# A change to a kernel

A Trainium2 kernel in raw Bass. Each change is traced through the code before it is run; then its result is given, and at the end why.

## The inputs

From the reference program:

~~~python
D_MODEL = 1024
BATCH = 1
SEQ = 2048
DEPTH = 1
CHUNK = 64
N_META = 16
D_MIX = 2 * D_MODEL
SB_WIDTH = D_MIX // 2
SB_HEAD_DIM = 64
SB_HEADS = SB_WIDTH // SB_HEAD_DIM
SB_QBLOCK = 128
SSD_WIDTH = D_MIX - SB_WIDTH
SSD_HEAD_DIM = 64
SSD_HEADS = SSD_WIDTH // SSD_HEAD_DIM
SSD_GROUPS = 2
SSD_HEADS_PER_GROUP = SSD_HEADS // SSD_GROUPS
SSD_STATE = 128
SSD_CONV = 4
SSD_XBC = SSD_WIDTH + 2 * SSD_GROUPS * SSD_STATE
IN_WIDTHS = (SB_WIDTH, SB_WIDTH, SB_WIDTH, SB_WIDTH, SSD_WIDTH, SSD_XBC, SSD_HEADS)
D_IN = sum(IN_WIDTHS)
EPS = 1e-5
DT_MIN = 1e-3
DT_MAX = 1e-1
kernel_name = "hybrid_stickbreak_ssd_block"
_drawn_inputs = setup_inputs
def setup_inputs(seed: int = 0) -> dict:
    key = jax.random.key(seed)
    ks = jax.random.split(key, 13)
    nrm = jax.random.normal
    x = nrm(ks[0], (BATCH, SEQ, D_MODEL), jnp.float32)
    meta_tokens = nrm(ks[1], (N_META, D_MODEL), jnp.float32)
    norm_w = 1.0 + 0.02 * nrm(ks[2], (DEPTH, D_MODEL), jnp.float32)
    w_in = nrm(ks[3], (DEPTH, D_MODEL, D_IN), jnp.float32) * D_MODEL ** -0.5
    conv_w = nrm(ks[4], (DEPTH, SSD_CONV, SSD_XBC), jnp.float32) * SSD_CONV ** -0.5
    conv_b = 0.02 * nrm(ks[5], (DEPTH, SSD_XBC), jnp.float32)
    dt0 = jnp.exp(jax.random.uniform(ks[6], (DEPTH, SSD_HEADS), jnp.float32,
                                     minval=math.log(DT_MIN), maxval=math.log(DT_MAX)))
    dt_bias = dt0 + jnp.log(-jnp.expm1(-dt0))
    a_log = jnp.log(jax.random.uniform(ks[7], (DEPTH, SSD_HEADS), jnp.float32, minval=1.0, maxval=16.0))
    d_skip = 1.0 + 0.1 * nrm(ks[8], (DEPTH, SSD_HEADS), jnp.float32)
    sb_norm_w = 1.0 + 0.02 * nrm(ks[9], (DEPTH, SB_WIDTH), jnp.float32)
    ssd_norm_w = 1.0 + 0.02 * nrm(ks[10], (DEPTH, SSD_WIDTH), jnp.float32)
    w_out = nrm(ks[11], (DEPTH, D_MIX, D_MODEL), jnp.float32) * D_MIX ** -0.5
    final_norm_w = 1.0 + 0.02 * nrm(ks[12], (D_MODEL,), jnp.float32)
    return {"x": x, "meta_tokens": meta_tokens, "norm_w": norm_w, "w_in": w_in,
            "conv_w": conv_w, "conv_b": conv_b, "dt_bias": dt_bias, "a_log": a_log,
            "d_skip": d_skip, "sb_norm_w": sb_norm_w, "ssd_norm_w": ssd_norm_w,
            "w_out": w_out, "final_norm_w": final_norm_w}
def setup_inputs(seed=0):
    import zlib
    import numpy as np
    out = dict(_drawn_inputs(seed))
    spreads = {}
    factors = {'meta_tokens': 2.964,
     'conv_b': 3.799,
     'sb_norm_w': 5.717,
     'ssd_norm_w': 5.745,
     'final_norm_w': 2.892}
    for name, (base, spread) in spreads.items():
        noise = np.random.default_rng([zlib.crc32(name.encode()), seed]).standard_normal(out[name].shape)
        drawn = base * np.exp(spread * noise) if base else spread * noise
        out[name] = jnp.asarray(drawn.astype(out[name].dtype))
    for name, factor in factors.items():
        out[name] = (out[name] * factor).astype(out[name].dtype)
    return out
~~~

## The kernel

This version passes the check below. Parts that the changes do not touch are left out, as marked.

~~~python
from contextlib import ExitStack
import concourse.bass as bass
from concourse import mybir
ALU = mybir.AluOpType
ACT = mybir.ActivationFunctionType
F32 = mybir.dt.float32
F32R = mybir.dt.float32r
BF16 = mybir.dt.bfloat16
P = 128
D = 1024
KB = D // P
SEQ = 2048
META = 16
T = META + SEQ
NT = SEQ // P
W = 512
NW = SEQ // W
HEAD = 64
HEADS = 16
PAIRS = HEADS // 2
STATE = 128
GROUPS = 2
HPG = HEADS // GROUPS
CONV = 4
XBC = D + 2 * GROUPS * STATE
XB = XBC // P
EPS = 1e-5
START = 4
MB = 2 * KB
Q_SCALE = HEAD ** -0.5
NEVER = -(2.0 ** 100)
class Memory:
# ... lines 33 to 38 left out
        for n, sem in enumerate(self.semaphores):
# ... lines 40 to 44 left out
    def sbuf(self, name, shape, dt=F32):
        return self.ctx.enter_context(self.nc.sbuf_tensor(name, shape, dt))
    def psum(self, name, shape, dt=F32):
        return self.ctx.enter_context(self.nc.psum_tensor(name, shape, dt))
    def sem(self, name):
        self.semaphores.append(self.nc.alloc_semaphore(name))
        return self.semaphores[-1]
    def sems(self, name, n):
        return [self.sem(f"{name}_{i}") for i in range(n)]
    def adopt(self, early):
        self.semaphores.extend(early.semaphores)
class Early:
    def __init__(self, nc, ctx):
        self.nc, self.ctx, self.semaphores = nc, ctx, []
    def sbuf(self, name, shape, dt=F32):
        return self.ctx.enter_context(self.nc.sbuf_tensor(name, shape, dt))
    def sem(self, name):
        self.semaphores.append(self.nc.alloc_semaphore(name))
        return self.semaphores[-1]
    def sems(self, name, n):
        return [self.sem(f"{name}_{i}") for i in range(n)]
def spread(column_block, n):
    return column_block.unsqueeze(2).to_broadcast([column_block.shape[0], column_block.shape[1], n])
class Front:
    def __init__(self, nc, ctx, norm_w, w_dt, dt_rows):
        self.norm_w, self.w_dt, self.dt_rows = norm_w, w_dt, dt_rows
        def sbuf(name, shape, dt=F32):
            return ctx.enter_context(nc.sbuf_tensor(name, shape, dt))
        self.half = sbuf("f_half", [P, 2, KB, W])
# ... lines 74 to 81 left out
def norm_start(nc, x, meta, front, dt_tok):
    with ExitStack() as ctx:
        m = Memory(nc, ctx)
        SLOTS = 4
        PTS = 3
# ... lines 87 to 192 left out
        def _(pe):
# ... lines 194 to 196 left out
            def turn(t):
# ... lines 198 to 201 left out
                for b in range(KB):
                    last = nc.tensor.transpose(pt[t % PTS][:, b, 0:n], xn[s][0:n, b * P:(b + 1) * P], ident[0:n, 0:n])
                last.then_inc(turned, 1)
            def dt_parts(t):
# ... lines 206 to 209 left out
                for k in range(KB):
                    j = k % 4
                    last = nc.tensor.matmul(pparts[32 * j:32 * (j + 1), 0:n], wd[:, k, :], target(t)[:, k, :],
# ... lines 213 to 227 left out
def front_stage(nc, x, w_pairs, conv_wb, front, dt_tok, scratch):
# ... lines 229 to 246 left out
    FRAMES = LEAD + META
# ... lines 248 to 292 left out
    def conv_steps():
        done, count = {}, 0
# ... lines 295 to 303 left out
    with ExitStack() as ctx:
        m_ = Memory(nc, ctx)
        half, meta_u, ident, fold, nw, power, wd = (front.half, front.meta_u, front.ident, front.fold, front.nw,
# ... lines 307 to 331 left out
        sums, left_hi, left_lo = m_.sem("f_sums"), m_.sem("f_left_hi"), m_.sem("f_left_lo")
# ... lines 333 to 449 left out
        def _(pe):
            BANKS = (bank_x, bank_z, bank_y, bank_x, bank_y, bank_z, bank_y)
# ... lines 452 to 460 left out
            def multiply(m):
# ... lines 462 to 479 left out
                for k in range(KH):
                    if first:
                        await_right_low(pe, p, i, k)
                    for lhs, rhs in ((hi, t_hi[i]), (hi, t_lo[i]), (lo, t_hi[i])):
                        last = nc.tensor.matmul(BANKS[i][:, :], lhs[:, k, :], rhs[:, k, :],
# ... lines 485 to 487 left out
            def side_parts(n):
# ... lines 489 to 496 left out
                for k in range(KB):
                    j = k % 4
                    if SIDE[n] == "meta":
                        last = nc.tensor.matmul(side[32 * j:32 * (j + 1), 0:2 * P], meta_u[:, k, :],
                                                wst[n % 2][:, k, :, :].rearrange("p b c -> p (b c)"),
                                                start=(k < 4), stop=(k >= 4), skip_group_check=True)
                    else:
                        last = nc.tensor.matmul(side[32 * j:32 * (j + 1), 0:P], wd[:, k, :],
# ... lines 505 to 507 left out
            def side_fold(n):
                pe.wait_ge(side_kept, START + SIDE_AT[n] + 1)
                if SIDE[n] == "norm":
                    last = nc.tensor.matmul(side[:, 2 * P:2 * P + HEADS], parts[:, 0:P], fold[:, :], start=True, stop=True)
                elif kind(n) == "v":
                    last = nc.tensor.matmul(side[0:META, 2 * P:4 * P], fold[:, :], parts[:, :], start=True, stop=True)
                else:
                    for b in range(2):
                        last = nc.tensor.matmul(side[:, 2 * P + b * META:2 * P + (b + 1) * META],
                                                parts[:, b * P:(b + 1) * P], fold[:, :], start=True, stop=True)
                last.then_inc(side_second, 1)
            def turn_x(n):
# ... lines 520 to 522 left out
                for b in range(KB):
                    last = nc.tensor.transpose(pt[:, b, :], row[1][:, FRAMES + b * P:FRAMES + (b + 1) * P], ident[:, :])
                last.then_inc(turned, 1)
            def turn_values(n, c):
# ... lines 527 to 537 left out
                for b in range(4):
                    last = nc.tensor.transpose(turn_v[:, b, :], raw[:, b * P:(b + 1) * P], ident[:, :])
# ... lines 540 to 565 left out
        def _(act):
# ... lines 567 to 582 left out
            def finish(n, c):
                name = kind(n)
                scale = Q_SCALE if name == "q" else 1.0
# ... lines 586 to 606 left out
                else:
                    await_out(act, n, c, "high")
                    high, low = out_tile(n, c, "high"), out_tile(n, c, "low")
                    if c == 0:
# ... lines 611 to 614 left out
                        nc.scalar.activation(high[:, lead:lead + W].bitcast(F32R), bank_x[:, :], ACT.Copy,
                                             scale=scale).then_inc(act_out, 1)
                    else:
                        act.wait_ge({3: c22_ready, 1: c12_ready, 2: c21_ready}[c], START + n + 1)
                        nc.scalar.activation(high[:, 0:lead + W].bitcast(F32R), low[:, 0:lead + W], ACT.Copy,
                                             scale=scale).then_inc(act_out, 1)
# ... lines 621 to 766 left out
        def _(dve):
# ... lines 768 to 785 left out
            def low(n, c):
                scale = Q_SCALE if kind(n) == "q" else 1.0
# ... lines 788 to 813 left out
            def tap_step(out, shifted, blk, tap):
# ... lines 815 to 817 left out
                else:
                    dve.wait_ge(conv_step, START + conv_count[0])
                    done = nc.vector.scalar_tensor_tensor(out=out, in0=shifted, scalar=taps[:, blk, tap:tap + 1],
# ... lines 821 to 860 left out
            def finish_side(n):
                dve.wait_ge(side_second, START + SIDE_AT[n] + 1)
                if SIDE[n] == "norm":
                    done = nc.vector.tensor_tensor(dt_tok[:, 1 + norm_tile(n), 0, :], side[:, 2 * P:2 * P + HEADS],
# ... lines 865 to 886 left out
            def softplus(step):
# ... lines 888 to 892 left out
                else:
# ... lines 894 to 898 left out
                    nc.vector.tensor_tensor(dta, dt, front.rate[:, :].unsqueeze(1).to_broadcast([P, NT + 1, HEADS]),
                                            ALU.mult).then_inc(dt_step, 1)
# ... lines 901 to 983 left out
def over_heads(columns, n):
    return columns.unsqueeze(2).to_broadcast([columns.shape[0], columns.shape[1], n])
class ScanEarly(Early):
    def __init__(self, nc, ctx, scratch, d_cols):
        super().__init__(nc, ctx)
        self.scratch, self.d_cols = scratch, d_cols
        self.upper, self.later = self.sbuf("s_upper", [P, P]), self.sbuf("s_later", [P, P])
        self.ones, self.ident = self.sbuf("s_ones", [P, P]), self.sbuf("s_ident", [P, P])
# ... lines 992 to 997 stand in the diff
        sp.dma_start(self.xc[s][:, :, :], self.scratch["xbc"][:, :, bass.ds(i * (2 * P) + (s * P + META), P)]
                     .rearrange("b p t -> p b t")).then_inc(self.xc_loaded[s], 16)
# ... lines 1000 to 1005 stand in the diff
        for s in range(2):
            self.load_zt(sp, s, 0)
        sp.dma_start(self.d_col[:, :], self.d_cols).then_inc(self.d_loaded, 16)
    def constants(self, pool):
        nc = self.nc
        for tile in (self.upper, self.later):
            nc.gpsimd.memset(tile[:, :], 1.0).then_inc(self.filled, 1)
        nc.gpsimd.memset(self.ident[:, :], 0.0).then_inc(self.filled, 1)
        nc.gpsimd.memset(self.ones[:, :], 1.0).then_inc(self.made, 1)
        pool.wait_ge(self.filled, 3)
        nc.gpsimd.affine_select(out=self.upper[:, :], in_=self.upper[:, :], compare_op=ALU.is_ge, fill=0.0, base=0,
                                pattern=[[1, P]], channel_multiplier=-1).then_inc(self.made, 1)
        nc.gpsimd.affine_select(out=self.later[:, :], in_=self.later[:, :], compare_op=ALU.is_gt, fill=0.0, base=0,
                                pattern=[[-1, P]], channel_multiplier=1).then_inc(self.made, 1)
        nc.gpsimd.affine_select(out=self.ident[:, :], in_=self.ident[:, :], compare_op=ALU.not_equal, fill=1.0,
                                base=0, pattern=[[-1, P]], channel_multiplier=1).then_inc(self.made, 1)
def scan_start(nc, scratch, dt_tok, state, scan, attention):
    with ExitStack() as ctx:
        m = Memory(nc, ctx)
        xc = m.sbuf("s0_xc", [P, KB + GROUPS, META])
        ident = m.sbuf("s0_ident", [P, P])
        ones, later = m.sbuf("s0_ones", [META, META]), m.sbuf("s0_later", [META, META])
        b_tok = m.sbuf("s0_b", [META, GROUPS, STATE])
        decay = m.sbuf("s0_decay", [META, HEADS])
        xdt, xde = m.sbuf("s0_xdt", [META, D]), m.sbuf("s0_xde", [META, D])
        px = m.psum("s0_px", [META, KB, P])
# ... lines 1032 to 1037 stand in the diff
        summed, state_ready = m.sem("s0_summed"), m.sem("s0_state_ready")
        m.start()
        block = ctx.enter_context(nc.Block())
        @block.sync
# ... lines 1042 to 1050 stand in the diff
            nc.gpsimd.affine_select(out=ident[:, :], in_=ident[:, :], compare_op=ALU.not_equal, fill=1.0,
# ... lines 1052 to 1061 stand in the diff
                nc.tensor.transpose(px[:, b, :], xc[:, b, :], ident[:, :])
            for g in range(GROUPS):
                nc.tensor.transpose(pb[:, g, :], xc[:, KB + g, :], ident[:, :])
            nc.tensor.matmul(pd[:, :], later[:, :], dt_tok[0:META, 0, 1, :], start=True, stop=True).then_inc(turned, 1)
            pe.wait_ge(b_ready, START + 1)
            pe.wait_ge(xde_ready, START + 1)
            for g in range(GROUPS):
                last = nc.tensor.matmul(ps[:, g, :], b_tok[:, g, :], xde[:, g * W:(g + 1) * W], start=True, stop=True)
# ... lines 1070 to 1080 stand in the diff
                                    over_heads(dt_tok[0:META, 0, 0, :], HEAD), ALU.mult).then_inc(xdt_ready, 1)
            dve.wait_ge(xdt_ready, START + 1)
            dve.wait_ge(decay_ready, START + 1)
            nc.vector.tensor_tensor(xde[:, :].rearrange("p (h c) -> p h c", h=HEADS),
                                    xdt[:, :].rearrange("p (h c) -> p h c", h=HEADS),
                                    over_heads(decay[:, :], HEAD), ALU.mult).then_inc(xde_ready, 1)
            dve.wait_ge(summed, START + 1)
            nc.vector.tensor_copy(state[:, :, :], ps[:, :, :]).then_inc(state_ready, 1)
def scan_stage(nc, scratch, dt_tok, state, scan, attention):
    with ExitStack() as ctx:
        m = Memory(nc, ctx)
        GB = KB // GROUPS
        m.adopt(scan)
# ... lines 1094 to 1102 stand in the diff
        xde = [m.sbuf(f"s_xde{g}", [P, W]) for g in range(GROUPS)]
        yo = [m.sbuf(f"s_yo{g}", [P, W]) for g in range(GROUPS)]
        ysum = [m.sbuf(f"s_ysum{g}", [P, W]) for g in range(GROUPS)]
        xd = [m.sbuf(f"s_xd{g}", [P, GB, P]) for g in range(GROUPS)]
        yt = [m.sbuf(f"s_yt{g}", [P, GB, P]) for g in range(GROUPS)]
# ... lines 1108 to 1122 stand in the diff
        y_turned, xd_ready, yt_ready, gated_ready = (per_unit(n) for n in ("y_turned", "xd_ready", "yt_ready", "gated_ready"))
        stored = m.sems("s_stored", GROUPS)
        m.start()
        block = ctx.enter_context(nc.Block())
# ... lines 1127 to 1136 stand in the diff
            def step(i, j):
                for ahead, do in stages:
                    shift, unit = (j + ahead) // EACH, (j + ahead) % EACH
                    at = i + shift if shift else i
                    if not isinstance(at, int) or 0 <= at <= LAST:
                        do(unit // GROUPS, unit % GROUPS, at)
            for j in range(-2, EACH):
                step(0, j)
            with eng.Fori(1, LAST) as i:
                for j in range(EACH):
                    step(i, j)
            for j in range(EACH + 1):
                step(LAST, j)
        @block.sync
        def _(sp):
            def store(s, g, i):
                sp.wait_ge(gated_ready[s][g], i + 1 + START)
                sp.dma_start(scratch["mixed"][KB + g * GB:KB + (g + 1) * GB, :, bass.ds(i * (2 * P) + s * P, P)]
# ... lines 1155 to 1160 stand in the diff
                        sp.wait_ge(xd_ready[s][1], i + 1 + START)
                        scan.load_xc(sp, s, i + 1)
                    store(s, 1, i)
                    if more:
                        scan.load_zt(sp, s, i + 1)
            with sp.Fori(0, PAIRS_OF_CHUNKS - 1) as i:
                step(i, True)
            attention.loads(sp)
            step(PAIRS_OF_CHUNKS - 1, False)
            for g in range(GROUPS):
                sp.wait_ge(stored[g], 16 * NT + START)
        @block.gpsimd
# ... lines 1173 to 1182 stand in the diff
                nc.gpsimd.tensor_tensor(xd[g][:, :, :], xc[s][:, g * GB:(g + 1) * GB, :],
                                        spread(d_col[:, g * GB:(g + 1) * GB], P), ALU.mult).then_inc(xd_ready[s][g], 1)
            def gate(s, g, i):
                pool.wait_ge(zt_loaded[s], i * 16 + 16 + START)
                pool.wait_ge(yt_ready[s][g], i + 1 + START)
# ... lines 1188 to 1194 stand in the diff
            def front(s, g, i):
                if g == 0:
                    pe.wait_ge(xc_loaded[s], i * 16 + 16 + START)
                    pe.wait_ge(b_ready[1 - s], i + s + START)
                    pe.wait_ge(cbm_ready[1 - s], i + s + START)
                    for q in range(GROUPS):
                        nc.tensor.transpose(pbc[:, q, :], xc[s][:, KB + q, :], ident[:, :])
                    for q in range(GROUPS):
# ... lines 1203 to 1225 stand in the diff
                    last = nc.tensor.transpose(pyd[:, b * P:(b + 1) * P], ysum[g][:, b * P:(b + 1) * P], ident[:, :])
                last.then_inc(y_turned[s][g], 1)
            def multiply(s, g, i):
                ps, pg, count = before(s, g, i)
                pe.wait_ge(state_ready[1 - s][g], i + s + START)
                pe.wait_ge(yo_ready[ps][pg], count + START)
                nc.tensor.matmul(pyo[:, :], xc[s][:, KB + GROUPS + g, :], state[:, g, :],
                                 start=True, stop=True).then_inc(off_done[s][g], 1)
                pe.wait_ge(b_ready[s], i + 1 + START)
                pe.wait_ge(xde_ready[s][g], i + 1 + START)
                pe.wait_ge(state_ready[ps][pg], count + START)
                nc.tensor.matmul(pst[:, :], b_tok[s][:, g, :], xde[g][:, :], start=True, stop=True).then_inc(st_done[s][g], 1)
                pe.wait_ge(m_ready[s][g], i + 1 + START)
                pe.wait_ge(yt_ready[ps][pg], count + START)
                for h in range(HPG):
                    last = nc.tensor.matmul(pyd[:, h * HEAD:(h + 1) * HEAD], mt[g][:, h, :],
                                            xdt[g][:, h * HEAD:(h + 1) * HEAD], start=True, stop=True)
                last.then_inc(diag_done[s][g], 1)
            pipeline(pe, (1, front), (-1, turn), (0, multiply))
        @block.scalar
        def _(act):
            def front(s, g, i):
                if g == 0:
# ... lines 1249 to 1268 stand in the diff
                    nc.vector.tensor_tensor(cbm[s][:, :, :], pbc[:, GROUPS:2 * GROUPS, :],
                                            upper[:, :].unsqueeze(1).to_broadcast([P, GROUPS, P]),
# ... lines 1271 to 1296 stand in the diff
            def sum_y(s, g, i):
                dve.wait_ge(diag_done[s][g], i + 1 + START)
                dve.wait_ge(yo_ready[s][g], i + 1 + START)
                dve.wait_ge(y_turned[1 - s][g], i + s + START)
                nc.vector.tensor_tensor(ysum[g][:, :], yo[g][:, :], pyd[:, :], ALU.add).then_inc(ysum_ready[s][g], 1)
            def add_skip(s, g, i):
                dve.wait_ge(y_turned[s][g], i + 1 + START)
                dve.wait_ge(xd_ready[s][g], i + 1 + START)
# ... lines 1305 to 1307 left out
            pipeline(dve, (1, inputs), (-1, add_skip), (0, states), (1, weights), (0, sum_y))
# ... lines 1309 to 1315 left out
class AttentionEarly(Early):
    def __init__(self, nc, ctx, scratch):
        super().__init__(nc, ctx)
        self.scratch = scratch
        def ring(name, n, shape, dt=F32):
            return [self.sbuf(f"a_{name}{r}", list(shape), dt) for r in range(n)]
        self.k_high, self.k_low = ring("k_high", 2, (P, T), F32R), ring("k_low", 2, (P, T), F32R)
        self.v = ring("v", 2, (P, NT + 1, P))
        self.q_high, self.q_low = ring("q_high", 2, (P, W), F32R), ring("q_low", 2, (P, W), F32R)
        self.gate = ring("gate", 2, (P, W))
# ... lines 1326 to 1328 left out
        self.zeroed, self.made = self.sem("a_zeroed"), self.sem("a_made")
        self.k_loaded = [self.sems(f"k_loaded{slot}", 2) for slot in range(2)]
        self.v_loaded = self.sems("v_loaded", 2)
        self.q_loaded, self.gate_loaded = self.sems("q_loaded", 2), self.sems("gate_loaded", 2)
    def load_keys(self, sp, pair, part):
        slot = pair % 2
        t0, t1 = ((0, W + META), (W + META, T))[part]
        for tile, name in ((self.k_high, "k_hi"), (self.k_low, "k_lo")):
            sp.dma_start(tile[slot][:, t0:t1].bitcast(F32),
                         self.scratch[name][pair, :, t0:t1]).then_inc(self.k_loaded[slot][part], 16)
    def load_values(self, sp, pair):
# ... lines 1340 to 1342 left out
        sp.dma_start(self.v[slot][0:META, NT, :],
                     self.scratch["v"][SEQ:T, pair * P:(pair + 1) * P]).then_inc(self.v_loaded[slot], 16)
    def load_queries(self, sp, ch):
        pair, c, r = ch // NW, ch % NW, ch % 2
        for tile, name in ((self.q_high, "q_hi"), (self.q_low, "q_lo")):
            sp.dma_start(tile[r][:, :].bitcast(F32),
                         self.scratch[name][pair, :, c * W:(c + 1) * W]).then_inc(self.q_loaded[r], 16)
    def load_gate(self, sp, ch):
        pair, c, r = ch // NW, ch % NW, ch % 2
        sp.dma_start(self.gate[r][:, :], self.scratch["gate"][pair, :, c * W:(c + 1) * W]).then_inc(self.gate_loaded[r], 16)
# ... lines 1353 to 1360 left out
    def constants(self, pool):
        nc = self.nc
        for tile in (self.ident, self.ident16, self.never):
            nc.gpsimd.memset(tile[:, :], 0.0).then_inc(self.zeroed, 1)
        pool.wait_ge(self.zeroed, 3)
        for tile in (self.ident, self.ident16):
            nc.gpsimd.affine_select(out=tile[:, :], in_=tile[:, :], compare_op=ALU.not_equal, fill=1.0, base=0,
                                    pattern=[[-1, P]], channel_multiplier=1).then_inc(self.made, 1)
        nc.gpsimd.affine_select(out=self.never[:, :], in_=self.never[:, :], compare_op=ALU.is_gt, fill=NEVER, base=0,
                                pattern=[[-1, P]], channel_multiplier=1).then_inc(self.made, 1)
def attention_stage(nc, scratch, early, late):
# ... lines 1372 to 1376 left out
    KEEPS, RS, AS, ATS = 3, 6, 10, 3
# ... lines 1378 to 1400 left out
    BY_REAL = [n for n in range(N) if not is_tail(n)]
# ... lines 1402 to 1407 left out
    GROUP = [group(n) for n in range(N)]
    def member(n, qi):
        first, count = GROUP[n]
# ... lines 1411 to 1426 left out
    with ExitStack() as ctx:
# ... lines 1428 to 1431 left out
        k_high, k_low, q_high, q_low, v, gate = early.k_high, early.k_low, early.q_high, early.q_low, early.v, early.gate
# ... lines 1433 to 1441 left out
        ones = m_.psum("a_ones", [P, W])
        filled, made, ones_ready = m_.sem("a_filled"), early.made, m_.sem("ones_ready")
# ... lines 1444 to 1486 left out
        def _(pe):
# ... lines 1488 to 1516 left out
            def turn_block(m):
                first, count = GROUP[m]
                _, j, first_q, rows = block_of(m)
                last = first + count - 1
# ... lines 1521 to 1562 left out
        def _(act):
            nc.scalar.preload_act_table_set("sigmoid_and_others")
            def sigmoids(n):
# ... lines 1566 to 1568 left out
                for tile, scale, done in ((keep, -1.0, keep_ready), (beta, 1.0, beta_ready)):
# ... lines 1570 to 1574 left out
                    nc.scalar.activation(tile[side(n) % KEEPS][:, :, lo:lo + tn], z[n % 2][:, :, 0:tn], ACT.Sigmoid,
                                         scale=scale).then_inc(done, 1)
# ... lines 1577 to 1584 left out
        def _(dve):
# ... lines 1586 to 1588 left out
            def scan(n, *heads):
# ... lines 1590 to 1623 left out
        def _(pool):
# ... lines 1625 to 1629 left out
            def weigh(n):
                r = REAL[n]
                tn = mult_width(n)
                if r >= AS:
                    first, count = GROUP[BY_REAL[r - AS]]
# ... lines 1635 to 1648 left out
        self.scratch, self.w_out = scratch, w_out
# ... lines 1650 to 1668 left out
def output_stage(nc, scratch, x, group_w, final_w, out, early):
    with ExitStack() as ctx:
# ... lines 1671 to 1683 left out
        ones, power = m.sbuf("o_ones", [P, 1]), m.sbuf("o_power", [P, 2])
# ... lines 1685 to 1691 left out
        made, gw_loaded, fw_loaded = m.sem("o_made"), m.sem("gw_loaded"), m.sem("fw_loaded")
# ... lines 1693 to 1709 left out
        def pipeline(eng, front, back, prepare=lambda k: None):
            front(0, 0)
            for k in range(MB):
                prepare(k)
                if k == KB:
                    front(1, 0)
            def body(i, more):
                if not (isinstance(i, int) and i == 0):
                    front(1, i)
                back(0, i)
                if more:
                    front(0, i + 1)
                back(1, i)
            body(0, True)
            with eng.Fori(1, LOOPS - 1) as i:
                body(i, True)
            body(LOOPS - 1, False)
# ... lines 1727 to 1771 left out
        def _(pe):
            pe.wait_ge(made, START + 2)
            def back(s, i):
                pe.wait_ge(var_ready[1 - s], i + s + START)
                for q in range(2):
                    pe.wait_ge(reduced[s][q], i + 1 + START)
                    last = nc.tensor.matmul(pss[:, q:q + 1], sq_sum[s][:, q, :], ones[:, :], start=True, stop=True)
                last.then_inc(ssq_ready[s], 1)
# ... lines 1780 to 1803 left out
        def _(act):
            def prepare(k):
                act.wait_ge(w_loaded[k % STAGES], 16 * (k // STAGES + 1) + START)
                nc.scalar.activation(w_hi[:, k, :], staging[k % STAGES][:, :], ACT.Copy).then_inc(w_high, 1)
            def front(s, i):
# ... lines 1809 to 1818 left out
                nc.scalar.activation(g_hi[s][:, :, :], g[s][:, :, :], ACT.Copy).then_inc(g_high[s], 1)
# ... lines 1820 to 1825 left out
        def _(dve):
# ... lines 1827 to 1831 left out
            def front(s, i):
# ... lines 1833 to 1838 left out
                nc.vector.tensor_tensor(g[s][:, :, :], g[s][:, :, :], spread(gw[:, :], P), ALU.mult).then_inc(weighed[s], 1)
# ... lines 1840 to 1842 left out
            def back(s, i):
                dve.wait_ge(ssq_ready[s], i + 1 + START)
                nc.vector.tensor_scalar(var[s][:, :], pss[:, :], 1.0 / D, EPS, ALU.mult, ALU.add).then_inc(var_ready[s], 1)
# ... lines 1846 to 1848 left out
                for n in range(NH):
                    cols = slice(n * W, (n + 1) * W)
                    dve.wait_ge(acc_ready[s][n][0], i + 1 + START)
                    nc.vector.scalar_tensor_tensor(out=y[s][:, cols], in0=acc[n][0][:, :], scalar=rstd[s][:, 0:1],
                                                   in1=h[s][:, cols], op0=ALU.mult, op1=ALU.add).then_inc(half_added[s][n], 1)
                    dve.wait_ge(half_added[s][n], i + 1 + START)
                    dve.wait_ge(acc_ready[s][n][1], i + 1 + START)
                    nc.vector.scalar_tensor_tensor(out=y[s][:, cols], in0=acc[n][1][:, :], scalar=rstd[s][:, 1:2],
                                                   in1=y[s][:, cols], op0=ALU.mult, op1=ALU.add).then_inc(added[s][n], 1)
                dve.wait_ge(f_ssq_ready[s], i + 1 + START)
                nc.vector.tensor_scalar(f_var[s][:, :], f_ssq[s][:, :], 1.0 / D, EPS, ALU.mult,
                                        ALU.add).then_inc(f_var_ready[s], 1)
                dve.wait_ge(f_rstd_ready[s], i + 1 + START)
                if isinstance(i, int) and i == 0 and s == 0:
                    dve.wait_ge(fw_loaded, START + 16)
                nc.vector.scalar_tensor_tensor(out=y[s][:, :], in0=y[s][:, :], scalar=f_rstd[s][:, :], in1=fw[:, :],
                                               op0=ALU.mult, op1=ALU.mult).then_inc(y_ready[s], 1)
# ... lines 1866 to 1872 stand in the diff
        with ExitStack() as of_front:
            front = Front(nc, of_front, norm_w, w_dt, dt_rows)
            norm_start(nc, x, meta, front, dt_tok)
            front_stage(nc, x, w_pairs, conv_wb, front, dt_tok, scratch)
        output = OutputEarly(nc, ctx, scratch, w_out)
        with ExitStack() as of_attention:
            attention = AttentionEarly(nc, of_attention, scratch)
            with ExitStack() as of_scan:
                scan = ScanEarly(nc, of_scan, scratch, d_cols)
                state = of_scan.enter_context(nc.sbuf_tensor("state", [P, GROUPS, W], F32))
                scan_start(nc, scratch, dt_tok, state, scan, attention)
                scan_stage(nc, scratch, dt_tok, state, scan, attention)
            attention_stage(nc, scratch, attention, output)
        output_stage(nc, scratch, x, group_w, final_w, out, output)
def kernel(x, meta_tokens, norm_w, w_in, conv_w, conv_b, dt_bias, a_log, d_skip, sb_norm_w, ssd_norm_w, w_out,
# ... lines 1888 to 1891 left out
    def rows(a, b):
        return np.asarray(a).reshape(b, P).T
    w = np.asarray(w_in)[0]
    edges = np.cumsum([0, D, D, D, D, D, XBC, HEADS])
    q, k, v, sb_gate, z, xbc, dt = (w[:, a:b] for a, b in zip(edges[:-1], edges[1:]))
# ... lines 1897 to 1900 left out
    arrays = {
# ... lines 1902 to 1904 left out
        "w_pairs": pairs(np.concatenate([blocks(a) for a in (k, q, sb_gate, z, xbc, v)])),
        "w_dt": np.concatenate([dt, np.zeros_like(dt)], axis=1).reshape(KB, P, 2 * HEADS).transpose(1, 0, 2),
        "conv_wb": np.concatenate([np.asarray(conv_w)[0], np.asarray(conv_b)]).T.reshape(XB, P, CONV + 1).transpose(1, 0, 2),
        "dt_rows": np.stack([np.asarray(dt_bias)[0], np.asarray(a_log)[0]]),
        "d_cols": rows(np.repeat(np.asarray(d_skip)[0], HEAD), KB),
# ... lines 1910 to 1921 left out
~~~

## The check

Each version is built for the chip and then run in the instruction-level simulator with its race detector on. The run must end, and the outputs must be finite and agree with the reference within bounds. A version can fail by a data race, a semaphore race, a deadlock, NaN or inf, wrong values, a read of memory that it has not written, or a refusal by the build. The simulator fills memory that was never written with NaN and refuses most reads of bytes that still belong to an earlier tile.

## Change 1, to the kernel above

~~~diff
--- before.py
+++ after.py
@@ -992,6 +992,10 @@
         self.d_col = self.sbuf("s_d_col", [P, KB])
         self.xc = [self.sbuf(f"s_xc{s}", [P, XB, P]) for s in range(2)]
         self.zt = [self.sbuf(f"s_zt{s}", [P, KB, P]) for s in range(2)]
+        self.sums = self.sbuf("s_sums", [P, 3, NT, HEADS])
+        self.minus = self.sbuf("s_minus", [P, NT, HEADS])
+        self.cum = [[self.sbuf(f"s_cum{s}{g}", [P, HPG, P]) for g in range(GROUPS)] for s in range(2)]
+        self.cum_loaded = [self.sems(f"s_cum_loaded{s}", GROUPS) for s in range(2)]
         self.d_loaded, self.filled, self.made = self.sem("d_loaded"), self.sem("s_filled"), self.sem("s_made")
         self.xc_loaded, self.zt_loaded = self.sems("xc_loaded", 2), self.sems("zt_loaded", 2)
     def load_xc(self, sp, s, i):
@@ -1000,6 +1004,9 @@
     def load_zt(self, sp, s, i):
         sp.dma_start(self.zt[s][:, :, :], self.scratch["gate"][KB:MB, :, bass.ds(i * (2 * P) + s * P, P)]
                      .rearrange("b p t -> p b t")).then_inc(self.zt_loaded[s], 16)
+    def load_cum(self, sp, s, g, i):
+        sp.dma_start(self.cum[s][g][:, :, :], self.scratch["cum"][bass.ds(i * 2 + s, 1), g * HPG:(g + 1) * HPG, :]
+                     .to_broadcast([P, HPG, P])).then_inc(self.cum_loaded[s][g], 16)
     def loads(self, sp):
         for s in range(2):
             self.load_xc(sp, s, 0)
@@ -1032,6 +1039,12 @@
         pb = m.psum("s0_pb", [META, GROUPS, P])
         pd = m.psum("s0_pd", [META, HEADS])
         ps = m.psum("s0_ps", [P, GROUPS, W])
+        psums = m.psum("s0_psums", [P, 4, NT * HEADS])
+        steps = m.sbuf("s0_steps", [P, NT, HEADS])
+        by_step = [m.sbuf(f"s0_by_step{b}", [P, P]) for b in range(2)]
+        steps_ready, cum_done, sums_done, cum_ready, cum_stored = (m.sem(f"s0_{n}") for n in (
+            "steps_ready", "cum_done", "sums_done", "cum_ready", "cum_stored"))
+        sums_ready = m.sem("s0_sums_ready")
         loaded, made, ready = m.sem("s0_loaded"), m.sem("s0_made"), m.sem("s0_ready")
         turned, decay_ready, b_ready, xdt_ready, xde_ready = (m.sem(f"s0_{n}") for n in (
             "turned", "decay_ready", "b_ready", "xdt_ready", "xde_ready"))
@@ -1042,9 +1055,18 @@
         def _(sp):
             sp.dma_start(xc[:, :, :], scratch["xbc"][0:KB + GROUPS, :, 0:META]
                          .rearrange("b p t -> p b t")).then_inc(loaded, 16)
+            sp.wait_ge(cum_ready, START + 2)
+            for b in range(2):
+                sp.dma_start(scratch["cum"][b * (NT // 2):(b + 1) * (NT // 2), :, :].rearrange("t h l -> (t h) l"),
+                             by_step[b][:, :]).then_inc(cum_stored, 16)
             scan.loads(sp)
+            sp.wait_ge(cum_stored, START + 32)
+            for s in range(2):
+                for g in range(GROUPS):
+                    scan.load_cum(sp, s, g, 0)
         @block.gpsimd
         def _(pool):
+            scan.constants(pool)
             nc.gpsimd.memset(ident[:, :], 0.0).then_inc(made, 1)
             nc.gpsimd.memset(ones[:, :], 1.0).then_inc(made, 1)
             pool.wait_ge(made, START + 2)
@@ -1052,10 +1074,20 @@
                                     base=0, pattern=[[-1, P]], channel_multiplier=1).then_inc(ready, 1)
             nc.gpsimd.affine_select(out=later[:, :], in_=ones[:, :], compare_op=ALU.is_gt, fill=0.0, base=0,
                                     pattern=[[-1, META]], channel_multiplier=1).then_inc(ready, 1)
-            scan.constants(pool)
             attention.constants(pool)
         @block.tensor
         def _(pe):
+            pe.wait_ge(scan.made, START + 4)
+            pe.wait_ge(steps_ready, START + 1)
+            for b in range(2):
+                last = nc.tensor.matmul(psums[:, 3, b * P:(b + 1) * P],
+                                        steps[:, b * (NT // 2):(b + 1) * (NT // 2), :].rearrange("p t h -> p (t h)"),
+                                        scan.upper[:, :], start=True, stop=True)
+            last.then_inc(cum_done, 1)
+            for q, lhs in enumerate((scan.upper, scan.later, scan.ones)):
+                last = nc.tensor.matmul(psums[:, q, :], lhs[:, :], steps[:, :, :].rearrange("p t h -> p (t h)"),
+                                        start=True, stop=True)
+            last.then_inc(sums_done, 1)
             pe.wait_ge(ready, START + 2)
             pe.wait_ge(loaded, START + 16)
             for b in range(KB):
@@ -1070,11 +1102,20 @@
             last.then_inc(summed, 1)
         @block.scalar
         def _(act):
+            act.wait_ge(cum_done, START + 1)
+            for b in range(2):
+                nc.scalar.copy(by_step[b][:, :], psums[:, 3, b * P:(b + 1) * P]).then_inc(cum_ready, 1)
+            act.wait_ge(sums_done, START + 1)
+            nc.scalar.activation(scan.minus[:, :, :].rearrange("p t h -> p (t h)"), psums[:, 0, :], ACT.Copy,
+                                 scale=-1.0).then_inc(sums_ready, 1)
+            nc.scalar.activation(scan.sums[:, :, :, :].rearrange("p q t h -> p q (t h)"), psums[:, 0:3, :],
+                                 ACT.Exp).then_inc(sums_ready, 1)
             act.wait_ge(turned, START + 1)
             nc.scalar.activation(decay[:, :], pd[:, :], ACT.Exp).then_inc(decay_ready, 1)
             nc.scalar.activation(b_tok[:, :, :], pb[:, :, :], ACT.Copy).then_inc(b_ready, 1)
         @block.vector
         def _(dve):
+            nc.vector.tensor_copy(steps[:, :, :], dt_tok[:, 1:NT + 1, 1, :]).then_inc(steps_ready, 1)
             dve.wait_ge(turned, START + 1)
             nc.vector.tensor_tensor(xdt[:, :].rearrange("p (h c) -> p h c", h=HEADS),
                                     px[:, :, :].rearrange("p b (h c) -> p (b h) c", h=2),
@@ -1094,9 +1135,7 @@
         upper, later, ones, ident, d_col, xc, zt = (scan.upper, scan.later, scan.ones, scan.ident, scan.d_col, scan.xc,
                                                     scan.zt)
         b_tok = [m.sbuf(f"s_b{s}", [P, GROUPS, STATE]) for s in range(2)]
-        expo = [m.sbuf(f"s_expo{s}", [P, 3, HEADS]) for s in range(2)]
         cbm = [m.sbuf(f"s_cbm{s}", [P, GROUPS, P]) for s in range(2)]
-        ua = [m.sbuf(f"s_ua{g}", [P, HPG, P]) for g in range(GROUPS)]
         decay = [m.sbuf(f"s_decay{g}", [P, HPG, P]) for g in range(GROUPS)]
         mt = [m.sbuf(f"s_mt{g}", [P, HPG, P]) for g in range(GROUPS)]
         xdt = [m.sbuf(f"s_xdt{g}", [P, W]) for g in range(GROUPS)]
@@ -1108,15 +1147,12 @@
         gated = [m.sbuf(f"s_gated{g}", [P, GB, P]) for g in range(GROUPS)]
         px = m.psum("s_px", [P, GB, P])
         pbc = m.psum("s_pbc", [P, 2 * GROUPS, P])
-        pc = m.psum("s_pc", [P, 3, HEADS])
-        pseg = m.psum("s_pseg", [P, HPG, P])
         pyo, pyd, pst = m.psum("s_pyo", [P, W]), m.psum("s_pyd", [P, W]), m.psum("s_pst", [P, W])
         def per_unit(name):
             return [m.sems(f"{name}{s}", GROUPS) for s in range(2)]
         d_loaded, made, xc_loaded, zt_loaded = scan.d_loaded, scan.made, scan.xc_loaded, scan.zt_loaded
-        bc_ready, sums_ready = m.sems("bc_ready", 2), m.sems("sums_ready", 2)
-        b_ready, expo_ready, cbm_ready = m.sems("b_ready", 2), m.sems("expo_ready", 2), m.sems("cbm_ready", 2)
-        x_turned, ua_ready, seg_ready, decay_ready = (per_unit(n) for n in ("x_turned", "ua_ready", "seg_ready", "decay_ready"))
+        bc_ready, b_ready, cbm_ready = m.sems("bc_ready", 2), m.sems("b_ready", 2), m.sems("cbm_ready", 2)
+        x_turned, decay_ready = per_unit("x_turned"), per_unit("decay_ready")
         xdt_ready, xde_ready, m_ready = (per_unit(n) for n in ("xdt_ready", "xde_ready", "m_ready"))
         off_done, st_done, diag_done = (per_unit(n) for n in ("off_done", "st_done", "diag_done"))
         yo_ready, decayed, state_ready, ysum_ready = (per_unit(n) for n in ("yo_ready", "decayed", "state_ready", "ysum_ready"))
@@ -1127,10 +1163,20 @@
         PAIRS_OF_CHUNKS = NT // 2
         def before(s, g, i):
             return (s, 0, i + 1) if g else (1 - s, 1, i + s)
+        def heads(tile):
+            return tile[:, :].rearrange("p (h c) -> p h c", h=HPG)
         def dt_of(i, s, which, g):
             if isinstance(i, int):
                 return dt_tok[:, 1 + 2 * i + s, which, g * HPG:(g + 1) * HPG]
             return dt_tok[:, bass.ds(i * 2 + (1 + s), 1), which, g * HPG:(g + 1) * HPG].rearrange("p o h -> p (o h)")
+        def sums_of(i, s, which, hs):
+            if isinstance(i, int):
+                return scan.sums[:, which, 2 * i + s, hs]
+            return scan.sums[:, which, bass.ds(i * 2 + s, 1), hs].rearrange("p o h -> p (o h)")
+        def minus_of(i, s, h):
+            if isinstance(i, int):
+                return scan.minus[:, 2 * i + s, h:h + 1]
+            return scan.minus[:, bass.ds(i * 2 + s, 1), h:h + 1].rearrange("p o h -> p (o h)")
         def pipeline(eng, *stages):
             EACH = 2 * GROUPS
             LAST = PAIRS_OF_CHUNKS - 1
@@ -1155,6 +1201,10 @@
                              .rearrange("b p t -> p b t"), gated[g][:, :, :]).then_inc(stored[g], 16)
             def step(i, more):
                 for s in range(2):
+                    if more:
+                        for g in range(GROUPS):
+                            sp.wait_ge(decay_ready[s][g], i + 1 + START)
+                            scan.load_cum(sp, s, g, i + 1)
                     store(s, 0, i)
                     if more:
                         sp.wait_ge(off_done[s][1], i + 1 + START)
@@ -1173,10 +1223,17 @@
         def _(pool):
             pool.wait_ge(made, START + 4)
             pool.wait_ge(d_loaded, START + 16)
-            def spread_steps(s, g, i):
-                pool.wait_ge(seg_ready[1 - s][g], i + s + START)
-                nc.gpsimd.tensor_tensor(ua[g][:, :, :], upper[:, :].unsqueeze(1).to_broadcast([P, HPG, P]),
-                                        over_heads(dt_of(i, s, 1, g), P), ALU.mult).then_inc(ua_ready[s][g], 1)
+            def to_end(s, g, i):
+                hs = slice(g * HPG, (g + 1) * HPG)
+                pool.wait_ge(xdt_ready[s][g], i + 1 + START)
+                pool.wait_ge(st_done[1 - s][g], i + s + START)
+                nc.gpsimd.tensor_tensor(heads(xde[g]), heads(xdt[g]), over_heads(sums_of(i, s, 1, hs), HEAD),
+                                        ALU.mult).then_inc(xde_ready[s][g], 1)
+            def fade(s, g, i):
+                hs = slice(g * HPG, (g + 1) * HPG)
+                pool.wait_ge(off_done[s][g], i + 1 + START)
+                own = state[:, g, :].rearrange("p (h c) -> p h c", h=HPG)
+                nc.gpsimd.tensor_tensor(own, own, over_heads(sums_of(i, s, 2, hs), HEAD), ALU.mult).then_inc(decayed[s][g], 1)
             def skip(s, g, i):
                 pool.wait_ge(xc_loaded[s], i * 16 + 16 + START)
                 pool.wait_ge(yt_ready[1 - s][g], i + s + START)
@@ -1188,7 +1245,7 @@
                 pool.wait_ge(stored[g], i * 32 + 16 * s + START)
                 nc.gpsimd.tensor_tensor(gated[g][:, :, :], yt[g][:, :, :], zt[s][:, g * GB:(g + 1) * GB, :],
                                         ALU.mult).then_inc(gated_ready[s][g], 1)
-            pipeline(pool, (2, spread_steps), (1, skip), (-1, gate))
+            pipeline(pool, (1, to_end), (0, fade), (1, skip), (-1, gate))
         @block.tensor
         def _(pe):
             pe.wait_ge(made, START + 4)
@@ -1203,23 +1260,11 @@
                         last = nc.tensor.matmul(pbc[:, GROUPS + q, :], xc[s][:, KB + q, :], xc[s][:, KB + GROUPS + q, :],
                                                 start=True, stop=True)
                     last.then_inc(bc_ready[s], 1)
-                    pe.wait_ge(expo_ready[1 - s], i + s + START)
-                    for n, lhs in enumerate((upper, later, ones)):
-                        rhs = (dt_tok[:, 1 + 2 * i + s, 1, :] if isinstance(i, int) else
-                               dt_tok[:, bass.ds(i * 2 + (1 + s), 1), 1, :].rearrange("p o h -> p (o h)"))
-                        last = nc.tensor.matmul(pc[:, n, :], lhs[:, :], rhs, start=True, stop=True)
-                    last.then_inc(sums_ready[s], 1)
                 ps, pg, count = before(s, g, i)
                 pe.wait_ge(xdt_ready[ps][pg], count + START)
                 for b in range(GB):
                     last = nc.tensor.transpose(px[:, b, :], xc[s][:, g * GB + b, :], ident[:, :])
                 last.then_inc(x_turned[s][g], 1)
-                pe.wait_ge(ua_ready[s][g], i + 1 + START)
-                pe.wait_ge(decay_ready[ps][pg], count + START)
-                for half in range(2):
-                    hs = slice(half * (HPG // 2), (half + 1) * (HPG // 2))
-                    last = nc.tensor.matmul(pseg[:, hs, :], later[:, :], ua[g][:, hs, :], start=True, stop=True)
-                last.then_inc(seg_ready[s][g], 1)
             def turn(s, g, i):
                 pe.wait_ge(ysum_ready[s][g], i + 1 + START)
                 for b in range(GB):
@@ -1249,20 +1294,17 @@
                     act.wait_ge(bc_ready[s], i + 1 + START)
                     act.wait_ge(st_done[s][1], i + START)
                     nc.scalar.activation(b_tok[s][:, :, :], pbc[:, 0:GROUPS, :], ACT.Copy).then_inc(b_ready[s], 1)
-                    act.wait_ge(sums_ready[s], i + 1 + START)
-                    act.wait_ge(decayed[s][1], i + START)
-                    nc.scalar.activation(expo[s][:, :, :], pc[:, :, :], ACT.Exp).then_inc(expo_ready[s], 1)
-                act.wait_ge(seg_ready[s][g], i + 1 + START)
+                act.wait_ge(scan.cum_loaded[s][g], i * 16 + 16 + START)
                 act.wait_ge(m_ready[1 - s][g], i + s + START)
-                nc.scalar.activation(decay[g][:, :, :], pseg[:, :, :], ACT.Exp).then_inc(decay_ready[s][g], 1)
+                for h in range(HPG):
+                    last = nc.scalar.activation(decay[g][:, h, :], scan.cum[s][g][:, h, :], ACT.Exp,
+                                                bias=minus_of(i, s, g * HPG + h))
+                last.then_inc(decay_ready[s][g], 1)
             pipeline(act, (1, front))
         @block.vector
         def _(dve):
             dve.wait_ge(made, START + 4)
-            def heads(tile):
-                return tile[:, :].rearrange("p (h c) -> p h c", h=HPG)
             def inputs(s, g, i):
-                hs = slice(g * HPG, (g + 1) * HPG)
                 if g == 0:
                     dve.wait_ge(bc_ready[s], i + 1 + START)
                     dve.wait_ge(b_ready[s], i + 1 + START)
@@ -1271,26 +1313,20 @@
                                             ALU.mult).then_inc(cbm_ready[s], 1)
                 dve.wait_ge(x_turned[s][g], i + 1 + START)
                 dve.wait_ge(diag_done[1 - s][g], i + s + START)
+                dve.wait_ge(xde_ready[1 - s][g], i + s + START)
                 nc.vector.tensor_tensor(heads(xdt[g]), px[:, :, :].rearrange("p b (h c) -> p (b h) c", h=2),
                                         over_heads(dt_of(i, s, 0, g), HEAD), ALU.mult).then_inc(xdt_ready[s][g], 1)
-                dve.wait_ge(xdt_ready[s][g], i + 1 + START)
-                dve.wait_ge(expo_ready[s], i + 1 + START)
-                dve.wait_ge(st_done[1 - s][g], i + s + START)
-                nc.vector.tensor_tensor(heads(xde[g]), heads(xdt[g]), over_heads(expo[s][:, 1, hs], HEAD),
-                                        ALU.mult).then_inc(xde_ready[s][g], 1)
             def weights(s, g, i):
                 dve.wait_ge(decay_ready[s][g], i + 1 + START)
                 dve.wait_ge(cbm_ready[s], i + 1 + START)
-                nc.vector.tensor_tensor(mt[g][:, :, :], decay[g][:, :, :],
-                                        cbm[s][:, g, :].unsqueeze(1).to_broadcast([P, HPG, P]),
-                                        ALU.mult).then_inc(m_ready[s][g], 1)
+                nc.vector.scalar_tensor_tensor(out=mt[g][:, :, :], in0=decay[g][:, :, :], scalar=1.0,
+                                               in1=cbm[s][:, g, :].unsqueeze(1).to_broadcast([P, HPG, P]),
+                                               op0=ALU.min, op1=ALU.mult).then_inc(m_ready[s][g], 1)
             def states(s, g, i):
                 hs = slice(g * HPG, (g + 1) * HPG)
                 dve.wait_ge(off_done[s][g], i + 1 + START)
-                nc.vector.tensor_tensor(heads(yo[g]), heads(pyo), over_heads(expo[s][:, 0, hs], HEAD),
+                nc.vector.tensor_tensor(heads(yo[g]), heads(pyo), over_heads(sums_of(i, s, 0, hs), HEAD),
                                         ALU.mult).then_inc(yo_ready[s][g], 1)
-                own = state[:, g, :].rearrange("p (h c) -> p h c", h=HPG)
-                nc.vector.tensor_tensor(own, own, over_heads(expo[s][:, 2, hs], HEAD), ALU.mult).then_inc(decayed[s][g], 1)
                 dve.wait_ge(decayed[s][g], i + 1 + START)
                 dve.wait_ge(st_done[s][g], i + 1 + START)
                 nc.vector.tensor_tensor(state[:, g, :], state[:, g, :], pst[:, :], ALU.add).then_inc(state_ready[s][g], 1)
@@ -1866,7 +1902,7 @@
             pipeline(dve, front, back, prepare)
 def hybrid_block(nc, x, meta, norm_w, w_pairs, w_dt, conv_wb, dt_rows, d_cols, group_w, w_out, final_w, out):
     shapes = {"k_hi": [PAIRS, P, T], "k_lo": [PAIRS, P, T], "q_hi": [PAIRS, P, SEQ], "q_lo": [PAIRS, P, SEQ],
-              "xbc": [XB, P, T], "gate": [MB, P, SEQ], "v": [T, D], "mixed": [MB, P, SEQ]}
+              "cum": [NT, HEADS, P], "xbc": [XB, P, T], "gate": [MB, P, SEQ], "v": [T, D], "mixed": [MB, P, SEQ]}
     scratch = {name: nc.dram_tensor(f"scratch_{name}", shape, F32, kind="Internal").ap() for name, shape in shapes.items()}
     with ExitStack() as ctx:
         dt_tok = ctx.enter_context(nc.sbuf_tensor("dt_tok", [P, NT + 1, 2, HEADS], F32))
~~~

### Trace

1. Hunks in diff order.
- `ScanEarly`: new SBUF tiles `sums` [P,3,16,16], `minus` [P,16,16] and four `cum` [P,8,128]; new semaphores `cum_loaded[s][g]`; new method `load_cum`.
- `scan_start` allocation: PSUM `psums` [P,4,256], SBUF `steps` and `by_step[2]`, six new semaphores.
- `scan_start` sync: stores `by_step` to `scratch["cum"]`, then issues four `load_cum`.
- `scan_start` gpsimd: `scan.constants(pool)` moves to the front.
- `scan_start` tensor: new waits on `scan.made` and `steps_ready`, then five matmuls into `psums`.
- `scan_start` scalar and vector: two copies to `by_step`, the `minus` and `sums` activations, the `steps` copy.
- `scan_stage` allocation: `expo`, `ua`, `pc`, `pseg` and their semaphores go.
- `scan_stage` engines: `to_end` and `fade` on Pool; per-head Exp with bias on ACT; `min` then `mult` in `weights`; SP reloads `cum`.
- `hybrid_block`: new DRAM scratch `cum` [16,16,128].

2. `ScanEarly` space. Per partition, `sums` is 3072 B, `minus` 1024 B and `cum` 4 × 4096 = 16384 B. In `scan_stage`, `expo` (2 × 192 B) and `ua` (2 × 4096 B) are removed. The total cannot be formed from the printed lines.

3. PSUM of `scan_start`. `px` is 4 KiB, `pb` 1 KiB, `pd` 64 B, `ps` 4 KiB, `psums` 4 KiB. With each rounded up to banks that is 2+1+1+2+2 = 8 banks of 2 KiB, the whole 16 KiB. It fits. `scan_stage` only frees PSUM.

4. DRAM `cum`. Does the layout match between store and load? `steps[:, b*8:(b+1)*8, :]` flattened has 128 columns (t h). As the stationary operand it gives output partitions (t h) and columns l, with `scan.upper` moving. The store goes to `scratch["cum"][b*8:(b+1)*8]` viewed as "(t h) l": a match. `load_cum` takes row `i*2+s` and heads `g*8..`, repeated over P as a source. The first loads wait `cum_stored >= START + 32`, the full sum of both stores, so the data has landed.

5. The wait values of `scan_start`. Its own semaphores belong to `m = Memory(nc, ctx)` and every wait on them uses START = 4: `made, START + 2`, `ready, START + 2`, `loaded, START + 16`. Semaphores of `scan` are different objects, made by `Early.sem`, whose printed body only allocates and appends. They join a `Memory` through `m.adopt(scan)`, and that line stands in `scan_stage`, not in `scan_start`.

6. What base do `scan` semaphores have during `scan_start`? `constants` runs there, and its own wait is `pool.wait_ge(self.filled, 3)` after exactly three memset increments of `filled`. That bound is meaningful only with base 0: with base 4, the wait of 3 would be met before any memset and order nothing. `AttentionEarly.constants` has the same form, `pool.wait_ge(self.zeroed, 3)`. In `scan_stage`, after `m.adopt(scan)` and `m.start()`, the waits become `pe.wait_ge(made, START + 4)`, and `xc_loaded` is awaited at `i*16 + 16 + START` for a load issued in `scan_start`. So START enters after adoption. The body of `start` is left out, but in `scan_start` its list cannot hold unadopted semaphores.

7. The new wait `pe.wait_ge(scan.made, START + 4)` in `scan_start`. It needs 8. Increments of `scan.made` in `constants`: the `ones` memset, then affine_select for `upper`, `later` and `ident`: 1, 2, 3, 4. No other printed line of the stage increments it. The moved `scan.constants(pool)` adds none; it only runs earlier. `made` stops at 4 and PE waits for 8.

8. Can anything else raise it by 4? The four further units would come with `scan_stage`'s `m.start()`, which follows `scan_start`'s Block. That block cannot end while PE is at its first instruction. PE never issues `cum_done`, so ACT stays at `act.wait_ge(cum_done, START + 1)`. DVE increments `steps_ready`, then stays at `turned`. SP stays at `cum_ready, START + 2`, so `scan.loads(sp)` is not reached either. Only Pool finishes. This is a hang on every schedule.

9. A second place behind it: `psums` holds planes of 1 KiB, so q = 2 and q = 3 share the second bank. After `cum_done`, ACT reads `psums[:, 3, ...]` while PE goes on to `psums[:, q, :]` for q = 0, 1, 2 with no wait on `cum_ready`. The Trainium skill's PSUM page says that a TensorE write and a ScalarE read in one bank and quadrant collide even at disjoint columns. Nothing orders the q = 2 write with those reads. In `scan_stage`, `dve.wait_ge(b_ready[s], i + 1 + START)` separates a similar pair on `pbc`: ScalarE's and VectorE's reads of disjoint columns in one bank. This is a real fault, but it lies after the wait of step 7.

10. `to_end` on Pool. For unit (0,g), i = 0: `xdt_ready[0][g] >= 5`, and `st_done[1][g] >= 4`, met at the start. For (1,g), i = 3: `st_done[0][g] >= 8`, the fourth use. For (1,g), i = 7: 12. DVE's rewrite of `xdt[g]` waits both `diag_done` and the new `xde_ready[1 - s][g]`, so both readers are covered. Both operands are SBUF, legal for GpSimd.

11. `fade`. Pool scales `state[:, g, :]` after `off_done[s][g]`, DVE adds `pst` after `decayed[s][g]`, and PE reads after `state_ready[1 - s][g]`. The chain is closed. Removing `expo` removes its overwrite waits; `sums` and `minus` are written once, in the earlier stage.

12. `cum` ring. SP reloads (s,g) after `decay_ready[s][g] >= i + 5`, and ACT reads after `cum_loaded[s][g] >= 16i + 20`. Trips i = 0, 3, 7 ask 20, 68 and 132, against 4 plus 1, 4 and 8 loads of 16. One load per semaphore is in flight. The increment sits on the last of eight ACT instructions; the skill's PSUM page calls the ScalarE queue strict FIFO. Pipeline order gives no cycle: in one step DVE `inputs(j+1)` precedes `states(j)`, and Pool `to_end(j+1)` precedes `fade(j)`.

13. Values. Above the diagonal, Exp(cum[l] − cum[p]) may exceed 1; `min` with 1.0 clips it before the masked `cbm` multiplies, so even an Inf becomes 1 and then 0. That closes the value question.

14. Ranking. The PE wait of step 7 is PE's first instruction in the changed stage and cannot be met on any schedule: 4 increments from base 0 against 8. The bank conflict of step 9 is unreachable behind it. The residual doubt is the left-out body of `Memory`, but `pool.wait_ge(self.filled, 3)` fixes the base. The forecast is a deadlock in `scan_start`.

Verdict before the run: it deadlocks (chance of passing: 4 in 100).

### Result

The version deadlocked.

~~~text
DeadlockException: Deadlock detected!
simulate(): machine quiescent with 13 timeline(s) still parked — deadlock:
  Core 0: PE waits for PL, PL waits for SP, SP waits for ACT, ACT waits for PE.
  The program has branches, so an instruction said to be still to come may never run.
  Core 0: PE is stuck at I-12717 (EventSemaphore, just before kernel.py:1083): s_made (Sem126) is 4 and must be >= 8. PL I-12796 (EventSemaphore) would add 4, but comes 8 instructions after I-12775, where PL is stuck.
  Core 0: PL is stuck at I-12775 (EventSemaphore, just before kernel.py:43): barrier_Pool_Activation_PE_DVE_SP_gather (Sem96) is 0 and must be >= 4
~~~

## Trying a fix

Steps 6 and 7 found it: PE's new wait, just before kernel.py:1083, is the message's s_made, 4 against 8; PL's later addition of 4 is START. The bound must become 4. Step 9's unordered pair on the second psums bank needs a cum_ready wait too.

~~~diff
--- before.py
+++ after.py
@@ -1078,5 +1078,5 @@
         @block.tensor
         def _(pe):
-            pe.wait_ge(scan.made, START + 4)
+            pe.wait_ge(scan.made, 4)
             pe.wait_ge(steps_ready, START + 1)
             for b in range(2):
@@ -1085,4 +1085,5 @@
                                         scan.upper[:, :], start=True, stop=True)
             last.then_inc(cum_done, 1)
+            pe.wait_ge(cum_ready, START + 2)
             for q, lhs in enumerate((scan.upper, scan.later, scan.ones)):
                 last = nc.tensor.matmul(psums[:, q, :], lhs[:, :], steps[:, :, :].rearrange("p t h -> p (t h)"),
~~~

The four increments in constants now meet the bound and cover upper, later and ones. ACT needs only cum_done for its two copies, so the new cum_ready wait closes no cycle and puts both reads before the q = 2 write. No space or semaphore is added. What remains is whatever the early hang hid in scan_stage: the moved Pool work, the cum ring and the register-indexed bias, whose counts appear closed. Chance of passing: 83 in 100.

The patched version produced NaN or inf.

~~~text
NonfiniteError: dt.float32@s_cum01_set+128:[[1024, 128], [1, 128]]_acted has 14 nonfinite elements, 0.08544921875%
~~~

### A second try, on top of the first

The first fault is gone: PE passed the wait, and the run reached scan_stage, where a fault hidden behind it shows. The message names s_cum01 at offset 128 after an activation: s = 0, g = 1, h = 1, hence head 9. Its 14 elements are 0.0854% of 128 × 128. ACT takes Exp of cum[l] − cum[p]; above the diagonal that difference is positive, and past about 88 fp32 overflows. The min in weights comes afterwards, but the simulator refuses the Inf when Exp produces it, so step 13 was wrong. The exponent has to be clipped before Exp. Relu of cum[p] − cum[l], then Exp with scale −1, does so on ACT. The stored column needs the positive sign, and a semaphore must order Relu before Exp.

~~~diff
--- before.py
+++ after.py
@@ -1109,5 +1109,5 @@
             act.wait_ge(sums_done, START + 1)
             nc.scalar.activation(scan.minus[:, :, :].rearrange("p t h -> p (t h)"), psums[:, 0, :], ACT.Copy,
-                                 scale=-1.0).then_inc(sums_ready, 1)
+                                 scale=1.0).then_inc(sums_ready, 1)
             nc.scalar.activation(scan.sums[:, :, :, :].rearrange("p q t h -> p q (t h)"), psums[:, 0:3, :],
                                  ACT.Exp).then_inc(sums_ready, 1)
@@ -1154,5 +1154,5 @@
         d_loaded, made, xc_loaded, zt_loaded = scan.d_loaded, scan.made, scan.xc_loaded, scan.zt_loaded
         bc_ready, b_ready, cbm_ready = m.sems("bc_ready", 2), m.sems("b_ready", 2), m.sems("cbm_ready", 2)
-        x_turned, decay_ready = per_unit("x_turned"), per_unit("decay_ready")
+        x_turned, decay_ready, clipped = per_unit("x_turned"), per_unit("decay_ready"), per_unit("s_clipped")
         xdt_ready, xde_ready, m_ready = (per_unit(n) for n in ("xdt_ready", "xde_ready", "m_ready"))
         off_done, st_done, diag_done = (per_unit(n) for n in ("off_done", "st_done", "diag_done"))
@@ -1299,7 +1299,8 @@
                 act.wait_ge(m_ready[1 - s][g], i + s + START)
                 for h in range(HPG):
-                    last = nc.scalar.activation(decay[g][:, h, :], scan.cum[s][g][:, h, :], ACT.Exp,
-                                                bias=minus_of(i, s, g * HPG + h))
-                last.then_inc(decay_ready[s][g], 1)
+                    nc.scalar.activation(decay[g][:, h, :], scan.cum[s][g][:, h, :], ACT.Relu, scale=-1.0,
+                                         bias=minus_of(i, s, g * HPG + h)).then_inc(clipped[s][g], 1)
+                act.wait_ge(clipped[s][g], i * HPG + HPG + START)
+                nc.scalar.activation(decay[g][:, :, :], decay[g][:, :, :], ACT.Exp, scale=-1.0).then_inc(decay_ready[s][g], 1)
             pipeline(act, (1, front))
         @block.vector
~~~

Exp now sees no positive argument, so it cannot overflow; entries above the diagonal become 1 and the masked cbm removes them. Eight Relu increments per visit meet HPG × (i + 1) + START, and decay_ready still follows every read of cum and every write of decay. Four semaphores are added against twelve removed by the change. The remaining risk is a later fault in the rest of scan_stage that neither run reached. Chance of passing: 86 in 100.

The patched version passed the check.

The pass confirms both waits and the clip together on inputs from `setup_inputs`; it was not run on a chip. The patch cures both faults. No run tested the `cum_ready` wait alone; it also holds back q = 0 and 1, whose bank the copies do not read. `min` in `weights` is now redundant, and `minus` holds the sum without the sign change. "above the diagonal" is false: `upper` keeps l >= p, so the overflow is at l < p. "is START" and the negative sign of the steps, which comes from `front.rate`, rest on left-out lines.

## Why change 1 failed

The deciding rule for the deadlock comes from the code: `constants` waits for bare counts, `pool.wait_ge(self.filled, 3)`, so the semaphores of `scan` start at 0 and take the START offset only on adoption. Before the change, PE in `scan_start` waited only for that stage's own semaphores and read no tile of `scan`.

A chip would hang too (not run): the count cannot reach 8 by the program's own order, and the Trainium skill's hang page lists unsatisfiable semaphore waits as a cause.

The second rule is the simulator's: the run was refused for the nonfinite elements that an instruction wrote, before the mask could remove them. By arithmetic, `min` turns an Inf into 1 and the mask turns that into 0, so no wrong output value was shown: the fault shown is the nonfinite intermediate itself, which the check refuses. Earlier, `pseg` was the product of `later` and `ua`, a sum over the steps k with p < k <= l. For l < p that sum is empty, so Exp saw 0. A difference of two running sums loses this: with negative steps it is positive there, and has to be bounded before Exp.

The trace in hindsight. The forecast of a deadlock was right, and steps 6 to 8 decided it.

Step 13 is false in "Above the diagonal": the masked entries have l < p, below it in `decay`'s [p, l] layout. Its "That closes the value question" is false too: the first try's run was refused for nonfinite elements. The check lists "NaN or inf" among the failures, and `min` acts only after Exp has written `decay`. A bound on the exponent, taken before Exp, was the thing to look for.

Step 9's missing order is real in the code, but no run showed it by itself. The patched version has the `cum_ready` wait before the three sums.

To carry over. When a wait on an early-allocated semaphore is added to a stage before its adoption, check which base it has there: here a START offset belongs only after `m.adopt(scan)` and `m.start()`. When a sum over a range becomes a difference of running sums, check the sign of the masked entries before Exp.
